# A change to a kernel

A Trainium2 kernel in Tile. Each change is traced through the code before it is run; then its result is given, and at the end why.

## The inputs

From the reference program:

~~~python
D_MODEL = 2048
BATCH = 1
SEQ = 256
DEPTH = 1
MIX_WIDTH = D_MODEL
RWKV_WIDTH = MIX_WIDTH // 2
RWKV_HEAD = 64
RWKV_HEADS = RWKV_WIDTH // RWKV_HEAD
DECAY_LORA = 64
AAA_LORA = 64
GATE_LORA = 160
RWKV_LN_EPS = 64e-5
ATT_WIDTH = MIX_WIDTH - RWKV_WIDTH
ATT_HEAD = 128
ATT_HEADS = ATT_WIDTH // ATT_HEAD
ATT_KV_HEADS = 2
IDX_HEADS = 16
IDX_HEAD = 64
TOPK_MAX = 256
Q_BLOCK = 128
ROPE_THETA = 500000.0
N_MEM = 256
CROSS_HEADS = 4
CROSS_HEAD = 128
D_FF = 4 * D_MODEL
NORM_EPS = 1e-5
RWKV_SPLITS = (RWKV_WIDTH, RWKV_WIDTH, RWKV_WIDTH, DECAY_LORA, AAA_LORA, GATE_LORA)
ATT_SPLITS = (ATT_WIDTH, ATT_KV_HEADS * ATT_HEAD, ATT_KV_HEADS * ATT_HEAD,
              IDX_HEADS * IDX_HEAD, IDX_HEAD, IDX_HEADS)
RWKV_COLS = sum(RWKV_SPLITS)
ATT_COLS = sum(ATT_SPLITS)
IN_COLS = RWKV_COLS + ATT_COLS
CHUNK = 64
N_META = 16
HEAD_DIM = 128
SB_HEADS = 8
FOX_HEADS = 8
SB_WIDTH = SB_HEADS * HEAD_DIM
FOX_WIDTH = FOX_HEADS * HEAD_DIM
MIX_WIDTH_2 = SB_WIDTH + FOX_WIDTH
def setup_inputs(seed=0):
    out = dict(first_inputs(seed))
    for name, value in second_inputs(seed + 1).items():
        if name != "x":
            out[name + "_2"] = value
    return out
def setup_inputs(seed=0):
    import zlib
    import numpy as np
    out = dict(_drawn_inputs(seed))
    spreads = {}
    factors = {'lnx_w': 3.428,
     'lnx_b': 3.432,
     'norm_cross': 7.908,
     'norm_mem': 5.568,
     'fox_q_gain_2': 5.643,
     'fox_k_gain_2': 6.148,
     'sb_out_gain_2': 8.11,
     'fox_out_gain_2': 13.262,
     'norm_ffn_2': 7.985}
    for name, (base, spread) in spreads.items():
        noise = np.random.default_rng([zlib.crc32(name.encode()), seed]).standard_normal(out[name].shape)
        drawn = base * np.exp(spread * noise) if base else spread * noise
        out[name] = jnp.asarray(drawn.astype(out[name].dtype))
    for name, factor in factors.items():
        out[name] = (out[name] * factor).astype(out[name].dtype)
    return out
~~~

## The kernel

This version passes the check below. Parts that the changes do not touch are left out, as marked.

~~~python
import math
from contextlib import ExitStack
import numpy as np
import concourse.bass as bass
import concourse.tile as tile
from concourse import mybir
F32 = mybir.dt.float32
F32R = mybir.dt.float32r
I32 = mybir.dt.int32
U32 = mybir.dt.uint32
AF = mybir.ActivationFunctionType
OP = mybir.AluOpType
AX = mybir.AxisListType
PSUM = bass.MemoryType.PSUM
S = 256
D = 2048
KT = D // 128
NMETA = 16
SP = S + NMETA
NEG = -1.0e30
MARK = -3.0e38
EXPH = math.exp(-0.5)
DFF = 8192
NKEY = 128
# ... lines 25 to 32 left out
    def rot(dh, half):
        m = np.zeros((128, 128), f)
        for o in range(128):
            i = o % dh
            if i < half:
                m[o + half, o] = -1
            elif i < 2 * half:
                m[o - half, o] = 1
        return m
# ... lines 42 to 90 left out
CA = ["bones", "cen", "id64", "r128", "r64", "gmask", "et1", "et2", "et4", "et8", "et16", "id32", "mtop",
      "cstart", "invf", "caus", "cbias"]
CB = ["sbbias", "tri", "foxbias", "hsel16"]
_A0 = 3360
W_COLS = [[(3072, 128)], [(_A0 + 2560, 64), (3328, 32), (_A0 + 2624, 16), (None, 16)], [(3200, 128)]]
_DSA = [[(_A0 + 1536 + 128 * _j, 128)] for _j in range(8)]
_DSA += [[(_A0 + 1024 + 128 * _j, 128)] for _j in range(4)]
_DSA += [[(_A0 + 128 * _j, 128)] for _j in range(8)]
KIND = [("lead", _j, 0) for _j in range(3)]
# ... lines 100 to 107 left out
NCOL_IN = len(W_COLS)
def _gather_cols(w, cols):
    out = []
    for tilecols in cols:
        for c0, n in tilecols:
            out.append(np.zeros((w.shape[0], n), w.dtype) if c0 is None else w[:, c0:c0 + n])
    return np.concatenate(out, 1)
def _blocks(w, order="cols", group=None):
    k, n = w.shape
    b = w.reshape(k // 128, 128, n // 128, 128)
    if group is None:
        b = b.transpose(2, 0, 1, 3).reshape(-1, 128, 128)
    else:
        kt = k // 128
        b = b.reshape(kt // group, group, 128, n // 128, 128).transpose(0, 3, 1, 2, 4).reshape(-1, 128, 128)
    return np.ascontiguousarray(b.reshape(-1, 8, 128, 128).transpose(0, 2, 1, 3))
def _pcol(v):
    return np.ascontiguousarray(np.asarray(v).reshape(-1, 128).T)
VEC = {}
# ... lines 127 to 129 left out
    def add(name, cols):
        VEC[name] = (sum(q.shape[1] for q in parts), cols.shape[1])
        parts.append(cols)
# ... lines 133 to 147 left out
def _tT(x):
    x = np.asarray(x)
    return np.ascontiguousarray(x.reshape(x.shape[0], KT, 128).transpose(2, 1, 0))
def _layout(inp):
# ... lines 152 to 170 left out
    o["w_up"] = _blocks(a["w_up"][0])
    o["w_down"] = _blocks(a["w_down"][0], group=16)
    o["meta"] = _tT(a["meta_tokens_2"])
    w2 = a["w_in_2"][0]
    fl = np.concatenate([w2[:, 7168:], w2[:, 7168:], np.zeros((D, 112), w2.dtype)], 1)
    qkv = w2[:, :6144].reshape(D, 2, 3, 8, 128).transpose(0, 1, 3, 2, 4).reshape(D, 6144)
    o["w_in2"] = _blocks(np.concatenate([qkv[:, :3072], fl, qkv[:, 3072:], w2[:, 6144:7168]], 1))
    o["w_out2"] = _blocks(a["w_out_2"][0])
    o["w_pq"] = _blocks(a["peer_w_query_2"][0])
    o["keys"] = np.ascontiguousarray(a["peer_sub_keys_2"][0].reshape(16, NKEY, 128).transpose(2, 0, 1))
    u = a["peer_u_2"][0].reshape(NKEY, NKEY, KT, 128)
    o["pu"] = np.ascontiguousarray(
        u.transpose(1, 3, 2, 0).reshape(NKEY, 128, 2, 8, 128).transpose(0, 2, 1, 3, 4)).reshape(2 * NKEY, 128, 8, 128)
    v = a["peer_v_2"][0].reshape(NKEY, NKEY, 2, 1024)
    o["pv"] = np.ascontiguousarray(v.transpose(1, 2, 0, 3)).reshape(2 * NKEY, 128, 8, 128)
    return o
INS = ["x", "mem", "pos", "vecs", "ident", "iota", "consts_a", "dups", "consts_b", "w_in", "lora", "gup", "w_kvc", "w_mix",
       "w_qc", "w_oc", "w_up", "w_down", "meta", "w_in2", "w_out2", "w_pq", "keys", "pu", "pv"]
EVERY1, EVERY2, EVERY3 = (6, 6, 7), 8, 6
QB = 4
RAW, PARTS = 4, 4
HS = [slice(0, 64), slice(64, 128)]
def _offsets(names):
    cc = _const_arrays()
    o, n = {}, 0
    for k in names:
        o[k] = (n, cc[k].shape[1])
        n += cc[k].shape[1]
    return o, n
class Kernel:
    def __init__(self, ctx, tc, io, out, vec):
        self.ctx, self.tc, self.nc, self.io, self.out = ctx, tc, tc.nc, io, out
        self.vec = vec
    def pool(self, name, bufs=1, ctx=None, **kw):
        return (ctx or self.ctx).enter_context(self.tc.tile_pool(name=name, bufs=bufs, **kw))
    def mm(self, out, l, r, start=True, stop=True):
        self.nc.tensor.matmul(out, l, r, start=start, stop=stop)
    def gtt(self, out, a, b, op):
        self.nc.gpsimd.tensor_tensor(out, a, b, op=op)
    def vtt(self, out, a, b, op):
        return self.nc.vector.tensor_tensor(out, a, b, op=op)
    def stt(self, out, a, s, b, op0, op1):
        return self.nc.vector.scalar_tensor_tensor(out, a, s, b, op0=op0, op1=op1)
    def ts(self, out, a, s1, s2, op0, op1=None):
        if op1 is None:
            self.nc.vector.tensor_scalar(out, a, s1, None, op0=op0)
        else:
            self.nc.vector.tensor_scalar(out, a, s1, s2, op0=op0, op1=op1)
    def act(self, out, a, f, **kw):
        self.nc.scalar.activation(out, a, f, **kw)
    def acp(self, out, a, **kw):
        return self.nc.scalar.activation(out, a, AF.Copy, **kw)
    def v(self, name, i):
        o, n = self.vec[name]
        return self.vecs[:, o + i:o + i + 1]
    def ps(self, name="ps"):
        return self.pps.tile([128, 512], F32, name=name, tag="ps")
    def half(self, ap, pin=False):
        with self.tc.high_priority():
            raw = self.praw.tile([128, 8, 128], F32, name="raw", tag="raw")
# ... lines 231 to 234 left out
            for q in range(0, 8, QB):
                h, l = (p.tile([128, QB, 128], F32R, name=n, tag=n) for p, n in ((self.phi, "whi"), (self.plo, "wlo")))
# ... lines 237 to 242 left out
    def block(w, b, n=1):
        t, o = w[b // QB], b % QB
        return t[:, o] if n == 1 else t[:, o:o + n].rearrange("p a b -> p (a b)")
    def linear(self, w, h0, ncol, nkt, xh, xl, n, evac, t0=0, c0=0, more=()):
        blk = h0 * 8
        cur = None
        for c in range(c0, c0 + ncol):
            p = self.ps("plin") if c in more else self.plin.tile([128, 512], F32, name="plin", tag="plin")
            nn = n(c) if callable(n) else n
            tt = t0(c) if callable(t0) else t0
            xs = slice(tt, tt + nn)
            for kt in range(nkt):
                if blk % 8 == 0 or cur is None:
                    cur = self.ahead.pop(0) if self.ahead else self.half(w[blk // 8])
                b = blk % 8
                hi, lo = (self.block(x, b) for x in cur)
                self.mm(p[:, :nn], hi, xh[:, kt, xs], kt == 0, False)
                self.mm(p[:, :nn], hi, xl[:, kt, xs], False, False)
                self.mm(p[:, :nn], lo, xh[:, kt, xs], False, kt == nkt - 1)
                blk += 1
                yield
            evac(c, p[:, :nn])
    def drive(self, dense, streams, every, pace=(), flush=True):
        every = every if isinstance(every, tuple) else (every,) * len(streams)
        for i, _ in enumerate(dense):
            now = [st for st, e in zip(streams, every) if i % e == e - 1 and st]
            if now:
                with ExitStack() as c:
                    for e in pace:
                        c.enter_context(self.tc.issue_after(self.last[e].ins))
                    for st in now:
                        self.step(st)
        while flush and any(streams):
            for st in streams:
                self.step(st)
    def lin(self, *a, **kw):
        for _ in self.linear(*a, **kw):
            pass
    @staticmethod
    def step(st):
        while st:
            try:
                next(st[0])
                return
            except StopIteration:
                st.pop(0)
    def split(self, hi, lo, src, scale=None):
        if scale is None:
            self.acp(hi, src)
            self.vtt(lo, src, hi.bitcast(F32), OP.subtract)
        else:
            self.acp(hi, src, scale=scale)
            self.stt(lo, src, scale, hi.bitcast(F32), OP.mult, OP.subtract)
    def rsqrt(self, y, x, scale=None, eps=None, floor=None):
        sh = list(x.shape)
        v = self.psm.tile([128, 8], F32, name="rsv", tag="rsv", bufs=4)[:sh[0], :sh[1]]
        h = self.psm.tile([128, 8], I32, name="rsh", tag="rsh", bufs=4)[:sh[0], :sh[1]]
        t = self.psm.tile([128, 8], F32, name="rst", tag="rst", bufs=4)[:sh[0], :sh[1]]
# ... lines 301 to 306 left out
        for _ in range(3):
# ... lines 308 to 310 left out
    def colsum(self, srcs, n):
        p = self.ps("pcs")
        for b in range((n + 127) // 128):
            m = min(128, n - 128 * b)
            for i, s in enumerate(srcs):
                self.mm(p[:m, b:b + 1], s[:, 128 * b:128 * b + m], self.ones[:, 0:1], i == 0, i == len(srcs) - 1)
        return p
    def bcast(self, dst, r, n, o=0):
        q = self.ps("pbc")
        for b in range((n + 127) // 128):
            m = min(128, n - 128 * b)
            self.mm(q[:, 128 * b:128 * b + m], r[:m, b:b + 1].to_broadcast([m, 128]), self.ident[:m, :m])
        self.nc.vector.tensor_copy(dst, q[:, :n])
    def small(self, name, n=2):
        return self.psm.tile([128, n], F32, name=name, tag="sm%d" % n, bufs=4)
    def run(self):
        nc, ctx = self.nc, self.ctx
        per = self.pool("per")
        self.ident = per.tile([128, 128], F32, name="ident")
        nvec = self.io["vecs"].shape[1]
        self.vecs = per.tile([128, nvec], F32, name="vecs")
        self.ones = per.tile([128, 128], F32, name="ones")
        nc.vector.memset(self.ones, 1.0)
        self.halfpi = per.tile([128, 1], F32, name="halfpi")
# ... lines 335 to 349 left out
        ts = []
# ... lines 351 to 365 left out
    def squares(self, t, acc, first, pool=False):
        if pool:
            self.gtt(t, t, t, OP.mult)
        else:
            self.act(t, t, AF.Square)
        if first:
            self.vtt(acc, t[:, 0:2], t[:, 2:4], OP.add)
        else:
            self.vtt(t[:, 0:2], t[:, 0:2], t[:, 2:4], OP.add)
            self.gtt(acc, acc, t[:, 0:2], OP.add)
    def inv_rms(self, dst, acc, eps):
        r = self.small("ldr")
        with self.tc.high_priority():
            p = self.colsum([acc[:, 0], acc[:, 1]], S)
            self.rsqrt(r, p[:, 0:2], 1.0 / D, eps)
            self.bcast(dst, r, S)
    def block1(self, c0):
# ... lines 383 to 392 left out
        ca = cp.tile([128, wid], F32, name="ca")
        C = {n: ca[:, o:o + w] for n, (o, w) in off.items()}
        self.C = C
        xh = xp.tile([128, KT, S], F32R, name="xh", tag="xh")
        xl = xp.tile([128, KT, S], F32R, name="xl", tag="xl")
        rx = ph.tile([128, S], F32, name="rx")
# ... lines 399 to 402 left out
        xacc = ph.tile([128, 2, S], F32, name="xacc")
        def xtile(q):
            tag, bufs = (("AR", 2), ("AR", 2), ("G2", 1), ("TM", 1))[q]
            return fr.tile([128, 4, S], F32, name="xq", tag=tag, bufs=bufs)
        self.load_norm(self.io["x"], "norm_mix", xh, xl, rx, 1e-5, xacc, self.io["w_in"], xtile)
        lora = fr.tile([128, 1024], F32, name="lora", tag="G1")
        gup = cp.tile([128, 1024], F32, name="gup")
        gupt = cp.tile([128, 1024], F32, name="gupt")
        th = gupt[0:64, 0:S]
        C["dup"], C["rdup"] = gupt[0:64, S:S + 128], gupt[0:64, S + 128:2 * S]
        def loads():
            for n, some in zip((2, 1, 1), (((lora, "lora", 0, 128),), ((ca, "consts_a", 0, 128),),
                                    ((gup, "gup", 0, 128), (gupt[0:64, S:2 * S], "dups", 0, 64), (gupt[64:96], "gup", 128, 160)))):
                for _ in range(n):
                    yield
                with self.tc.issue_after(self.load.ins):
                    for t, src, r0, r1 in some:
                        nc.sync.dma_start(t, self.io[src][r0:r1])
        self.gup, self.gupt = gup, gupt
        self.sga = kvp.tile([128, 8, S], F32, name="sga", tag="kv")
        self.aa = ph.tile([128, 8, S], F32, name="aa")
        self.yr = yp.tile([128, 8, S], F32, name="yr")
        pz = [cp.tile([128, S + 1], F32, name=f"pz{i}") for i in range(3)]
        for t in pz:
            nc.gpsimd.memset(t[:, 0:1], 0.0)
        def shift(c, p, dst):
            z = pz[c % 3]
            self.vtt(z[:, 1:], p, rx, OP.mult)
            d = fr.tile([128, S], F32, name="shd", tag="shd", bufs=2)
            self.gtt(d, z[:, 0:S], z[:, 1:], OP.subtract)
            return self.stt(dst, d, self.v("mu", c), z[:, 1:], OP.mult, OP.add)
        L = ph.tile([128, S], F32, name="L")
        M = ph.tile([128, S], F32, name="M")
        sM = ph.tile([128, S], F32, name="sM")
        XG = ph.tile([128, S], F32, name="XG")
# ... lines 438 to 453 left out
        def evac(c, p):
            kind, g, q = KIND[c]
            if kind == "dsa":
                self.dsa_evac(g, p)
            elif kind == "rwkv":
                w, j = divmod(q, 2)
                if q == 0:
                    hold(("y", g - 2))
                    cur["AR"] = fr.tile([128, 2, 2, S], F32, name="AR", tag="AR", bufs=2)
                if j == 0 and w:
                    hold(("kv", g - 1))
                    cur["KV"[w - 1]] = fr.tile([128, 2, S], F32, name="KV"[w - 1], tag="KV"[w - 1])
                shift(c, p, cur["AR"][:, j, 1] if w == 0 else cur["KV"[w - 1]][:, j])
                if q == 5:
                    rs.append(self.rwkv_group(g, cur["AR"], cur["K"], cur["V"], fr))
            elif g == 0:
                self.first = shift(c, p, L)
                self.act(th, L[0:64], AF.Tanh)
                ds.append(loads())
                ds.append(low_rank())
                ds.append(self.tables())
            elif g == 1:
                shift(c, p, M)
                self.act(sM[64:96], M[64:96], AF.Sigmoid)
                ds.append(self.dsa_ki())
            else:
                shift(c, p, XG)
                self.act(XG, XG, AF.Sigmoid)
        def hold(what):
            while what[1] >= 0 and what not in self.ready:
                self.step(rs)
# ... lines 485 to 487 left out
        def dense():
            yield from self.linear(self.io["w_in"], 0, NCOL_IN, KT, xh, xl, S, evac, more=(2,))
            rm = ph.tile([128, S], F32, name="rm")
            kv = self.kv = kvp.tile([128, 8, S], F32, name="kv", tag="kv")
            def tile(q):
                t = self.praw.tile([128, 4, S], F32, name="xq", tag="raw")
                nc.sync.dma_start(t, self.io["mem"][:, 4 * q:4 * q + 4])
                return t
# ... lines 496 to 502 left out
            def kv_evac(c, p):
                self.acp(kv[:, c], p)
                if c < 4:
                    self.squares(tile(c), xacc, c == 0)
# ... lines 507 to 512 left out
    def inv_sqrt(self, r, x, t):
        self.act(r, x, AF.Ln)
        self.act(r, r, AF.Exp, scale=-0.5)
        self.act(t, r, AF.Square)
        self.stt(t, t, -0.5, x, OP.mult, OP.mult)
        self.stt(r, t, 1.5, r, OP.add, OP.mult)
    def rwkv_group(self, g, AR, K, V, fr):
        nc, C = self.nc, self.C
        def tl(nm, shape=(128, 2, S), tag=None, bufs=1):
            return fr.tile(list(shape), F32, name=nm, tag=tag or nm, bufs=bufs)
        def flat(t):
            return t.rearrange("p j t -> p (j t)")
        def c4(t):
            return t.rearrange("p (c t) -> p c t", t=64)
        R = AR[:, :, 1]
# ... lines 528 to 548 left out
        TM = tl("TM", [128, 4, 2, 2, 128])
        def tokens(w, src):
            p = self.ps("ptm")
            for tb in range(2):
                for j in range(2):
                    o = 256 * tb + 128 * j
                    nc.tensor.transpose(p[:, o:o + 128], src[:, j, 128 * tb:128 * tb + 128], self.ident)
            self.acp(TM[:, w].rearrange("p b j f -> p (b j f)"), p)
# ... lines 557 to 580 left out
        B = a
# ... lines 582 to 585 left out
        def tm(w, cc, tb, j, hh):
            return TM[64 * cc:64 * cc + 64, w, tb, j, 64 * hh:64 * hh + 64]
        units = [(hh, tb, j) for hh in range(2) for tb in range(2) for j in range(2)]
        def tcol(tb, cc):
            return slice(128 * tb + 64 * cc, 128 * tb + 64 * cc + 64)
# ... lines 591 to 612 left out
        def bc8(n):
            return C[n][:, None, :].to_broadcast(s32)
        def f32v(t):
            return t.rearrange("p u t -> p (u t)")
        def v32(p):
            return p[:, 0:256].rearrange("p (u t) -> p u t", u=8)
        def mm32(out, l, r):
            for u in range(8):
                for i in range(4):
                    s = slice(32 * i, 32 * i + 32)
                    self.nc.tensor.matmul(out[s, 32 * u:32 * u + 32], l[s, u], r[s, u], start=True, stop=True,
                                          tile_position=(32 * i, 32 * i))
# ... lines 625 to 627 left out
        def v8(p):
            return p.rearrange("p (u t) -> p u t", u=8)
        AKV = tl("AKV", [128, 8, 64])
        def akv():
            pak = self.ps("pak")
            for u, (hh, tb, j) in enumerate(units):
                for cc in range(2):
                    self.mm(pak[HS[cc], 64 * u:64 * u + 64], G2[HS[cc], u, 0:64], tm(3, cc, tb, j, hh))
            self.acp(AKV, v8(pak))
        beside = [lambda: gram(G2, K), lambda: None, lambda: tokens(0, AR[:, :, 0]), lambda: tokens(1, B),
                  lambda: tokens(2, K), akv, lambda: None, lambda: None]
        for b in (2, 4, 8, 16):
# ... lines 640 to 645 left out
            X = tl("X", s32)
# ... lines 647 to 655 left out
        F = tl("F", [128, 8, 64])
# ... lines 657 to 665 left out
        X = tl("X", s32)
# ... lines 667 to 684 left out
        Q = tl("Q", [128, 8, 64])
        self.acp(Q, v8(pq))
        PT = tl("PT", [128, 2, 4, 64])
        pp = [self.ps("pp"), self.ps("pp")]
        for u, (hh, tb, j) in enumerate(units):
# ... lines 690 to 703 left out
        ST = tl("ST", [128, 4, 2, 64])
        MT = tl("MT", [128, 2, 2, 64])
        pr = [self.ps("pr"), self.ps("pr")]
        def v2(p, o):
            return p[:, 128 * o:128 * o + 128].rearrange("p (j t) -> p j t", j=2)
# ... lines 709 to 750 left out
        for tb in range(2):
# ... lines 752 to 793 left out
    def dsa_begin(self, ctx, yp, ph, rx):
        nc, C = self.nc, self.C
        dp = self.dp = self.pool("dp", 1, ctx)
        self.rx = rx
        self.tab = dp.tile([128, 4, S], F32, name="tab")
        self.qq = yp.tile([128, 8, S], F32, name="qq", tag="qq")
        self.dk = dp.tile([128, 2, S], F32, name="dk")
        self.dvm = dp.tile([128, 2, 2, 128], F32, name="dvm")
        self.ki = dp.tile([128, S], F32, name="ki")
        self.mb = dp.tile([128, 384], F32, name="mb")
        self.wi = dp.tile([128, 2, 16], F32, name="wi")
    def tables(self):
        nc, C, fr = self.nc, self.C, self.fr
        posi = fr.tile([128, S], I32, name="posi", tag="rt", bufs=2)
        nc.sync.dma_start(posi, self.io["pos"].to_broadcast([128, S]))
        posf = fr.tile([128, S], F32, name="posf", tag="rt", bufs=2)
# ... lines 810 to 816 left out
        for d in range(2):
            w = fr.tile([128, 2, S], F32, name="ang", tag="tmp", bufs=2)
# ... lines 819 to 829 left out
    def dsa_ki(self):
# ... lines 831 to 838 left out
        t = fr.tile([128, S], F32, name="rt", tag="rt", bufs=2)
# ... lines 840 to 843 left out
        for tb in range(2):
# ... lines 845 to 848 left out
    def rope(self, dst, rot, d):
        q = self.ps("prt")
        self.mm(q[:, 0:S], self.C[rot], dst)
        t = self.fr.tile([128, S], F32, name="rt", tag="rt", bufs=2)
        self.vtt(t, q[:, 0:S], self.tab[:, 2 * d + 1], OP.mult)
        self.gtt(dst, dst, self.tab[:, 2 * d], OP.mult)
        self.gtt(dst, dst, t, OP.add)
    def dsa_evac(self, c, p):
        fr, (d0, d1) = self.fr, self.ds
        if c < 8:
            if c == 0:
                self.sc = fr.tile([128, 384], F32, name="sc", tag="sc")
# ... lines 861 to 867 left out
        elif c < 12:
            t = fr.tile([128, S], F32, name="dv", tag="dv", bufs=2)
# ... lines 870 to 874 left out
    def dsa_rope(self, t):
        yield
        self.rope(t, "r128", 0)
    def dsa_v(self, j, t):
        yield
        q = self.ps("pdv")
        for b in range(2):
            self.nc.tensor.transpose(q[:, 128 * b:128 * b + 128], t[:, 128 * b:128 * b + 128], self.ident)
        self.acp(self.dvm[:, :, j], q[:, 0:256].rearrange("p (b d) -> p b d", b=2))
    def dsa_index(self, c):
# ... lines 885 to 888 left out
        for hh in range(2):
# ... lines 890 to 894 left out
            r = fr.tile([128, 384], F32, name="rl", tag="rl", bufs=2)
# ... lines 896 to 902 left out
    def dsa_topk(self):
        C, nc = self.C, self.nc
        sc = self.sc
        m8 = self.dp.tile([128, 2, 8], F32, name="m8")
# ... lines 907 to 918 left out
    def dsa_head(self, h):
# ... lines 920 to 929 left out
        z = fr.tile([128, 384], F32, name="z", tag="rl", bufs=2)
        st = self.small("dst", 8)
        for tb, sl in ((0, slice(0, 128)), (1, slice(128, 384))):
# ... lines 933 to 935 left out
        for tb, sl in ((0, slice(0, 128)), (1, slice(128, 384))):
            self.act(z[:, sl], z[:, sl], AF.Exp, scale=scale, bias=st[:, 2 + tb:3 + tb], accum_out=st[:, 4 + tb:5 + tb])
        nc.vector.reciprocal(st[:, 6:8], st[:, 4:6])
        for tb, sl in ((0, slice(0, 128)), (1, slice(128, 384))):
# ... lines 940 to 944 left out
        w = fr.tile([128, 384], F32, name="pT", tag="pT", bufs=2)
# ... lines 946 to 951 left out
    def norm_tile(self, k, src, gain, xh, xl, acc, pool):
        self.split(xh, xl, src, self.v(gain, k))
        self.sq_acc(acc, src, k == 0, pool)
    def sq_acc(self, acc, src, first, pool):
        if first:
            self.gtt(acc, src, src, OP.mult)
        else:
            t = pool.tile([128, S], F32, name="sqt", tag="sqt", bufs=2)
            self.gtt(t, src, src, OP.mult)
            self.gtt(acc, acc, t, OP.add)
    def rstd(self, acc, dst, eps, dim=D):
        p = self.colsum([acc], S)
        r = self.small("rr")
        self.rsqrt(r, p[:, 0:2], 1.0 / dim, eps)
        self.bcast(dst, r, S)
        return r
    def pair(self, pool):
        return pool.tile([128, KT, SP], F32R, name="ph", tag="ph"), pool.tile([128, KT, SP], F32R, name="pl", tag="pl")
    def block1_rest(self, top, kvp, xstack, ctx, xp, xh, xl):
# ... lines 971 to 976 left out
        h = self.h = hp.tile([128, KT, S], F32, name="h")
# ... lines 978 to 985 left out
        acc = wk.tile([128, S], F32, name="acc1", tag="acc", bufs=2)
        def mix(c, p):
            self.vtt(h[:, c], p, h[:, c], OP.add)
            self.norm_tile(c, h[:, c], "norm_cross", cxh[:, c, 0:S], cxl[:, c, 0:S], acc, wk)
        self.lin(self.io["w_mix"], 0, KT, KT, xh, xl, S, mix)
        xstack.close()
        rc = wk.tile([128, S], F32, name="rc", tag="rc", bufs=2)
# ... lines 993 to 1001 left out
    def cross(self, cp, cxh, cxl, rc):
# ... lines 1003 to 1005 left out
        vm = cp.tile([128, 2, 4, 128], F32, name="vm")
# ... lines 1007 to 1011 left out
        qc = cp.tile([128, 4, S], F32, name="qc")
        oh, ol = cp.tile([128, 4, S], F32R, name="oh"), cp.tile([128, 4, S], F32R, name="ol")
        todo = [[] for _ in range(4)]
        def query(c, p):
            self.vtt(qc[:, c], p, rc, OP.mult)
            todo[c].append(head(c))
        def head(c):
# ... lines 1019 to 1023 left out
            z = cp.tile([128, 2, S], F32, name="z", tag="z", bufs=4)
# ... lines 1025 to 1039 left out
            w = cp.tile([128, 2, S], F32, name="pT", tag="pT", bufs=3)
# ... lines 1041 to 1049 left out
        acc = wk.tile([128, S], F32, name="acc2", tag="acc", bufs=2)
        def out(c, p):
            self.vtt(h[:, c], p, h[:, c], OP.add)
            self.norm_tile(c, h[:, c], "norm_mlp", self.mxh[:, c, 0:S], self.mxl[:, c, 0:S], acc, wk)
        first = [self.plin.tile([128, 512], F32, name="plin", tag="plin") for _ in range(2)] + [self.ps("pc"), self.ps("pc")]
        w = [self.half(self.io["w_oc"][i]) for i in range(2)]
        def part(c, k):
            hi, lo = (self.block(x, 4 * (c % 2) + k) for x in w[c // 2])
            p = first[c][:, 0:S]
            self.mm(p, hi, oh[:, k], k == 0, False)
            self.mm(p, hi, ol[:, k], False, False)
            self.mm(p, lo, oh[:, k], False, k == 3)
        def stages():
            for st in todo:
                self.step(st)
# ... lines 1065 to 1076 left out
        self.rm = wk.tile([128, S], F32, name="rmlp", tag="rc", bufs=2)
        self.rstd(acc, self.rm, 1e-5)
    def mlp(self, up):
        nc, h, wk = self.nc, self.h, self.wk
        U = {}
        g12 = wk.tile([128, KT], F32, name="g12")
# ... lines 1083 to 1086 left out
        acc1 = wk.tile([128, S], F32, name="acc3", tag="acc", bufs=2)
        acc2 = wk.tile([128, S], F32, name="acc4", tag="acc", bufs=2)
        def up_cols(g, c0, n):
            if c0 == 0:
                U[g] = (up.tile([128, 16, S], F32R, name="uh", tag="uh", bufs=2),
                        up.tile([128, 16, S], F32R, name="ul", tag="ul", bufs=2))
            def evac(c, p):
                t = up.tile([128, S], F32, name="ut", tag="ut", bufs=3)
                self.vtt(t, p, self.rm, OP.mult)
                s = up.tile([128, S], F32, name="us", tag="us", bufs=3)
                self.act(s, t, AF.Relu)
                self.gtt(s, s, t, OP.mult)
                self.split(U[g][0][:, c], U[g][1][:, c], s)
            self.lin(self.io["w_up"], 32 * g + 2 * c0, n, KT, self.mxh, self.mxl, S, evac, c0=c0)
        def down(g):
            def evac(c, p):
                self.vtt(h[:, c], p, h[:, c], OP.add)
                if g == 3:
                    self.sq_acc(acc1, h[:, c], c == 0, up)
                    self.acp(h[:, c], h[:, c], scale=self.v("norm_final", c))
                    self.sq_acc(acc2, h[:, c], c == 0, up)
                    self.split(self.bxh[:, c, NMETA:], self.bxl[:, c, NMETA:], h[:, c], self.v("norm_mix_2", c))
            self.lin(self.io["w_down"], 32 * g, KT, 16, U[g][0], U[g][1], S, evac)
        up_cols(0, 0, 16)
# ... lines 1111 to 1124 left out
        r1b = wk.tile([128, S], F32, name="r1b", tag="rc", bufs=2)
        self.bcast(r1b, r1, S)
        for c in range(KT):
            self.gtt(h[:, c], h[:, c], r1b, OP.mult)
    def meta_tokens(self):
        nc, wk = self.nc, self.wk
        r12 = self.r12 = wk.tile([128, SP], F32, name="r12")
        mt = wk.tile([128, KT, NMETA], F32, name="mt", tag="mt")
        nc.sync.dma_start(mt, self.io["meta"])
        msq = wk.tile([128, KT, NMETA], F32, name="msq", tag="msq")
        self.gtt(msq, mt, mt, OP.mult)
        p = self.ps("pcs")
        for k in range(KT):
# ... lines 1138 to 1146 left out
    def block2(self):
# ... lines 1148 to 1154 left out
        ca = cb.tile([128, wid], F32, name="cbt")
        nc.sync.dma_start(ca, self.io["consts_b"])
        C = self.C = {n: ca[:, o:o + w] for n, (o, w) in off.items()}
        bxh, bxl, r12 = self.bxh, self.bxl, self.r12
        rs = wk.tile([128, S], F32, name="r12s", tag="rc", bufs=2)
# ... lines 1160 to 1162 left out
        sb = mp.tile([128, 8, S], F32, name="sb")
        fo = mp.tile([128, 8, S], F32, name="fo")
        gt = mp.tile([128, 8, S], F32, name="gt")
        yh, yl = self.pair(self.pool("xxb", 1, mx, side="right"))
        acc_sb = wk.tile([128, S], F32, name="accsb", tag="acc", bufs=2)
        acc_fo = wk.tile([128, S], F32, name="accfo", tag="acc", bufs=2)
        s0, s1 = [], []
        NB = [(0, 128), (128, 128), (256, 16)]
        X16 = b2.tile([16, SP], F32, name="X16")
        B16 = b2.tile([16, SP], F32, name="B16")
        ready = set()
        def after(*what):
            yield
            while not ready.issuperset(what):
                yield
        def forget(p):
            x = X16
            e = b2.tile([16, SP], F32, name="fe", tag="fe", bufs=1)
# ... lines 1181 to 1191 left out
        def values(t):
            vm = b2.tile([128, 3, 128], F32, name="vm", tag="vm", bufs=3)
            q = self.ps("pvt")
            for i, (o, n) in enumerate(NB):
                nc.tensor.transpose(q[:n, 128 * i:128 * i + 128], t[:, o:o + n], self.ident)
            self.acp(vm[:, 0:2], q[:, 0:256].rearrange("p (b d) -> p b d", b=2))
            self.acp(vm[:16, 2], q[:16, 256:384])
            return vm
        def stick(hd, q_, k_, v_):
# ... lines 1201 to 1207 left out
            z = b2.tile([128, 416], F32, name="z", tag="z", bufs=2)
            self.vtt(z, q[:, 0:416], C["sbbias"], OP.add)
            e = b2.tile([128, 416], F32, name="e", tag="e", bufs=2)
# ... lines 1211 to 1234 left out
        def fox(hd, q_, k_, v_):
            sq = b2.tile([128, S + SP], F32, name="fsq", tag="fsq", bufs=2)
# ... lines 1237 to 1256 left out
            A16 = b2.tile([16, S], F32, name="A16", tag="A16", bufs=2)
# ... lines 1258 to 1260 left out
            z = b2.tile([128, 528], F32, name="fz", tag="fz", bufs=2)
# ... lines 1262 to 1280 left out
            w = b2.tile([128, 640], F32, name="fw", tag="fw", bufs=2)
# ... lines 1282 to 1293 left out
        def merge(acc, src, gain, o, name):
# ... lines 1295 to 1299 left out
            rb = wk.tile([128, S], F32, name="rmg", tag="rc", bufs=2)
# ... lines 1301 to 1313 left out
        def evac(c, p):
            if c == 24:
                forget(p)
            elif c < 49:
                hd, w = divmod(c - (c > 24), 3)
                nn, n0 = ((S, NMETA), (SP, 0), (SP, 0))[w]
                t = cur[w] = b2.tile([128, nn], F32, name="qkv"[w] + "_", tag="qkv"[w], bufs=3)
                self.vtt(t, p, rs if c < 24 and w == 0 else r12[:, n0:], OP.mult)
                if w == 2:
                    st = (s0, s1)[hd % 2]
                    st.append((stick if hd < 8 else fox)(hd % 8, cur[0], cur[1], t))
                    if hd == 7:
                        s2.append(merge(acc_sb, sb, "sb_out_gain_2", 0, "s"))
                    elif hd == 15:
                        s2.append(merge(acc_fo, fo, "fox_out_gain_2", 8, "f"))
            else:
                self.vtt(gt[:, c - 49], p, r12[:, NMETA:], OP.mult)
                ready.add(("g", c - 49))
        s2 = []
        def ntok(c):
            return S if c > 48 or (c != 24 and (c - (c > 24)) % 3 == 0) else SP
# ... lines 1335 to 1338 left out
        acc = wk.tile([128, S], F32, name="acc5", tag="acc", bufs=2)
        self.pxh, self.pxl = self.pair(self.xa)
        def out(c, p):
            self.vtt(h[:, c], p, h[:, c], OP.add)
            self.norm_tile(c, h[:, c], "norm_ffn_2", self.pxh[:, c, 0:S], self.pxl[:, c, 0:S], acc, wk)
        self.lin(self.io["w_out2"], 0, KT, KT, yh, yl, S, out)
        self.rf = self.xa.tile([128, S], F32, name="rf")
# ... lines 1346 to 1348 left out
        with ExitStack() as c:
            tp = self.pool("tp", 1, c)
            for tb in range(2):
                for q in range(4):
                    p = self.ps("pht")
                    for k in range(4):
                        nc.tensor.transpose(p[:, 128 * k:128 * k + 128],
                                            h[:, 4 * q + k, 128 * tb:128 * tb + 128], self.ident)
                    t = tp.tile([128, 512], F32, name="ht", tag="ht", bufs=2)
                    self.acp(t, p)
                    nc.sync.dma_start(self.hd[tb][:, 512 * q:512 * q + 512], t)
        self.hstack.close()
    def experts_in(self):
        nc = self.nc
        es = ExitStack()
        sp = self.sp = self.pool("sp", 1, es)
        ap = self.pool("ap", 1, es)
        rf = self.rf
        self.iota = self.ones
        nc.sync.dma_start(self.iota, self.io["iota"])
        self.TI, self.TJ = (sp.tile([128, S], F32, name=n) for n in ("TI", "TJ"))
        self.TG = [x[:, :, S:SP] for x in (self.pxh, self.pxl)]
        def slot(name):
            return ap.tile([128, 32, S], F32, name=name, tag="A", bufs=4)
        s1, s2, s3 = (slot(n).rearrange("p c t -> p (c t)") for n in ("s1", "s2", "s3"))
        qx = s1[:, 0:4096].rearrange("p (c t) -> p c t", t=S)
        scv = s1[:, 4096:8192].rearrange("p (b c n) -> p b c n", b=2, n=NKEY)
        keys = s2[:, 0:2048].rearrange("p (c n) -> p c n", n=NKEY)
        nc.sync.dma_start(keys, self.io["keys"])
        pq = {}
        def query(c, p):
            self.vtt(qx[:, c], p, rf, OP.mult)
            if c % 4 == 0:
                pq[0], pq[1] = self.ps("psc"), self.ps("psc")
            for tb in range(2):
                self.mm(pq[tb][:, 128 * (c % 4):128 * (c % 4) + 128], qx[:, c, 128 * tb:128 * tb + 128], keys[:, c])
                if c % 4 == 3:
                    self.acp(scv[:, tb, c - 3:c + 1], pq[tb].rearrange("p (c n) -> p c n", c=4))
        self.lin(self.io["w_pq"], 0, KT, KT, self.pxh, self.pxl, S, query)
        A = self.A = {}
        built = self.built = [0]
        def expert(c, p):
            k, i = divmod(c, 32)
            if k not in A:
                A[k] = slot(f"A{k}")
            n = built[0]
            t = sp.tile([128, S], F32, name="et", tag="et", bufs=2)
            self.vtt(t, p, rf, OP.mult)
            if n < S:
                self.act(A[k][:, i, n:], t[:, n:], AF.Gelu)
            if n:
                self.act(t[:, :n], t[:, :n], AF.Gelu)
                self.gtt(A[k][:, i, :n], t[:, :n], A[k][:, i, :n], OP.mult)
            self.ndone = c + 1
        self.ndone = 0
        self.drive(self.linear(self.io["pu"], 0, NKEY, KT, self.pxh, self.pxl, S, expert),
                   [[self.choose(0, scv[:, 0], s2[:, 2048:4096], s2[:, 4096:8192]),
                     self.choose(1, scv[:, 1], s3[:, 2048:4096], s3[:, 4096:8192]), self.gates(slot)]], EVERY3, (1,))
        self.rstack.close()
        return es
    def gates(self, slot):
        nc, sp, A, iota = self.nc, self.sp, self.A, self.iota
        for k in range(4):
            if k not in A:
                A[k] = slot(f"A{k}")
        n = 2
        def add(o, p):
            g = sp.tile([128, n, 128], F32, name="G", tag="G", bufs=1)
            self.acp(g, p[:, :, 0])
            self.vtt(g, g, p[:, :, 1], OP.add)
            g = g.rearrange("p t j -> p j t")
            for k in range(4):
                d = min(max(self.ndone - 32 * k, 0), 32)
                a = A[k][:, :, o:o + n]
                if d:
                    self.gtt(a[:, :d], a[:, :d], g[:, 32 * k:32 * k + d], OP.mult)
                if d < 32:
                    nc.gpsimd.tensor_copy(a[:, d:], g[:, 32 * k + d:32 * k + 32])
            self.built[0] = o + n
        old = None
        tg = [x.bitcast(F32) for x in self.TG]
        for t0 in range(0, S, n):
            yield
            Pt = sp.tile([128, n, 128], F32R, name="Pt", tag="Pt", bufs=2)
            Qt = [sp.tile([128, 2, 128], F32R, name="Qt", tag="Qt", bufs=3) for _ in range(n)]
            for t in range(n):
                o = slice(t0 + t, t0 + t + 1)
                self.ts(Pt[:, t], iota, self.TI[:, o], None, OP.is_equal)
                a, b = divmod(t0 + t, 16)
                for i in range(2):
                    self.ts(Qt[t][:, i], iota, self.TJ[:, o], tg[i][:, a, b:b + 1], OP.is_equal, OP.mult)
            yield
            p = self.ps("pG").rearrange("p (t i j) -> p t i j", t=n, i=2)
            for t in range(n):
                self.mm(p[:, t], Pt[:, t], Qt[t])
            if old:
                add(*old)
            old = (t0, p)
        yield
        add(*old)
    def choose(self, tb, sc, buf, big):
        nc = self.nc
        pos = [0]
        def tk(n):
            pos[0] += n
            return buf[:, pos[0] - n:pos[0]]
        v16 = tk(256).rearrange("p (c k) -> p c k", k=16)
        i16 = tk(256).bitcast(U32).rearrange("p (c k) -> p c k", k=16)
        for c in range(16):
            yield
            for r in range(2):
                o = slice(8 * r, 8 * r + 8)
                nc.vector.max(v16[:, c, o], sc[:, c])
                nc.vector.max_index(i16[:, c, o], v16[:, c, o], sc[:, c])
                if r == 0:
# ... lines 1464 to 1466 left out
        nc.vector.tensor_copy(i16f, i16)
        vp = v16.rearrange("p (h w) k -> p h w k", w=2)
        ip = i16f.rearrange("p (h w) k -> p h w k", w=2)
        cand = big[:, 0:2048].rearrange("p (h a b) -> p h a b", a=16, b=16)
        eq = big[:, 2048:4096].rearrange("p (h a b) -> p h a b", a=16, b=16)
        sh = [128, 8, 16, 16]
        self.gtt(cand, vp[:, :, 0, :, None].to_broadcast(sh), vp[:, :, 1, None, :].to_broadcast(sh), OP.add)
        bv = tk(128).rearrange("p (h k) -> p h k", k=16)
        bj = tk(128).bitcast(U32).rearrange("p (h k) -> p h k", k=16)
# ... lines 1476 to 1485 left out
        for w in range(2):
            yield
            s = tk(128).bitcast(U32).rearrange("p (h k) -> p h k", k=16)
            if w == 0:
                self.ts(s, bj, 4, None, OP.logical_shift_right)
            else:
                self.ts(s, bj, 15, None, OP.bitwise_and)
            sf = tk(128).rearrange("p (h k) -> p h k", k=16)
            nc.vector.tensor_copy(sf, s)
            self.vtt(eq, sf[:, :, :, None].to_broadcast(sh), self.iota[:, None, None, 0:16].to_broadcast(sh), OP.is_equal)
            yield
            self.gtt(eq, eq, ip[:, :, w, None, :].to_broadcast(sh), OP.mult)
            yield
            x = tk(128)
            nc.vector.tensor_reduce(x.rearrange("p (h k) -> p h k", k=16), eq, axis=AX.X, op=OP.add)
            out.append(x)
        yield
        g = tk(128).rearrange("p (h k) -> p h k", k=16)
        self.vtt(g, bv, bv[:, :, 0:1].to_broadcast([128, 8, 16]), OP.subtract)
        self.act(g, g, AF.Exp)
        sm = tk(16)
        nc.vector.tensor_reduce(sm[:, 0:8], g, axis=AX.X, op=OP.add)
        nc.vector.reciprocal(sm[:, 8:16], sm[:, 0:8])
        self.vtt(g, g, sm[:, 8:16][:, :, None].to_broadcast([128, 8, 16]), OP.mult)
        out.append(g.rearrange("p h k -> p (h k)"))
        yield
        p = self.ps("ptk")
        for i, x in enumerate(out):
            nc.tensor.transpose(p[:, 128 * i:128 * i + 128], x, self.ident)
        ts = slice(128 * tb, 128 * tb + 128)
        for i, t in enumerate((self.TI, self.TJ)):
            self.acp(t[:, ts], p[:, 128 * i:128 * i + 128])
        o = slice(8 * tb, 8 * tb + 8)
        self.split(self.TG[0][:, o], self.TG[1][:, o], p[:, 256:384].rearrange("p (a b) -> p a b", b=16))
    def experts_out(self, es):
        nc, A = self.nc, self.A
        with ExitStack() as c:
            vp = self.pool("vp", 2, c)
            op = self.pool("op", 1, c)
            acc = self.pool("acc", 1, c, space=PSUM)
            P = [[acc.tile([128, 512], F32, name=f"o{b}{d}") for d in range(4)] for b in range(2)]
            for j in range(NKEY):
                w = A[j // 32][:, j % 32]
                with self.tc.high_priority():
                    wh, wl = vp.tile([128, S], F32R, name="wh"), vp.tile([128, S], F32R, name="wl")
                    self.split(wh, wl, w)
                for hf in range(2):
                    hi, lo = self.half(self.io["pv"][2 * j + hf])
                    first, last = j == 0, j == NKEY - 1
                    for d in range(2):
                        for b in range(2):
                            ts = slice(128 * b, 128 * b + 128)
                            for l, r, st, en in ((wh, hi, first, False), (wh, lo, False, False), (wl, hi, False, last)):
                                self.mm(P[b][2 * hf + d], l[:, ts], self.block(r, 4 * d, 4), st, en)
            res = op.tile([128, 2, D], F32, name="res")
            nc.sync.dma_start(res, self.hd.rearrange("b p d -> p b d"))
            for b in range(2):
                for d in range(4):
                    r = res[:, b, 512 * d:512 * d + 512]
                    self.vtt(r, P[b][d], r, OP.add)
                    nc.sync.dma_start(self.out[128 * b:128 * b + 128, 512 * d:512 * d + 512], r)
        es.close()
def kernel(**inputs):
# ... lines 1549 to 1553 left out
    for name in INS:
        a = np.ascontiguousarray(lay[name])
        arrays[f"in_{name}_dram"] = a
        io[name] = nc.dram_tensor(f"in_{name}_dram", a.shape, mybir.dt.from_np(a.dtype), kind="ExternalInput").ap()
    out = nc.dram_tensor("out_0_dram", (S, D), F32, kind="ExternalOutput").ap()
# ... lines 1559 to 1564 left out
~~~

## The check

Each version is built for the chip and then run in the instruction-level simulator with its race detector on. The run must end, and the outputs must be finite and agree with the reference within bounds. A version can fail by a data race, a semaphore race, a deadlock, NaN or inf, wrong values, a read of memory that it has not written, or a refusal by the build. The simulator fills memory that was never written with NaN and refuses most reads of bytes that still belong to an earlier tile. Tile gives a tile its slot at its first write; tiles of one tag take their slots in the order in which the code first writes them, while other ready work may be reordered; a deadlock over slots is found when the kernel is built.

## Change 1, to the kernel above

~~~diff
--- before.py
+++ after.py
@@ -187,6 +187,7 @@
 INS = ["x", "mem", "pos", "vecs", "ident", "iota", "consts_a", "dups", "consts_b", "w_in", "lora", "gup", "w_kvc", "w_mix",
        "w_qc", "w_oc", "w_up", "w_down", "meta", "w_in2", "w_out2", "w_pq", "keys", "pu", "pv"]
 EVERY1, EVERY2, EVERY3 = (6, 6, 7), 8, 6
+ZW = 512
 QB = 4
 RAW, PARTS = 4, 4
 HS = [slice(0, 64), slice(64, 128)]
@@ -1097,6 +1098,7 @@
                 self.act(s, t, AF.Relu)
                 self.gtt(s, s, t, OP.mult)
                 self.split(U[g][0][:, c], U[g][1][:, c], s)
+                self.zeros(1)
             self.lin(self.io["w_up"], 32 * g + 2 * c0, n, KT, self.mxh, self.mxl, S, evac, c0=c0)
         def down(g):
             def evac(c, p):
@@ -1107,6 +1109,17 @@
                     self.sq_acc(acc2, h[:, c], c == 0, up)
                     self.split(self.bxh[:, c, NMETA:], self.bxl[:, c, NMETA:], h[:, c], self.v("norm_mix_2", c))
             self.lin(self.io["w_down"], 32 * g, KT, 16, U[g][0], U[g][1], S, evac)
+        self.gd = self.tc.dram_tile([NKEY * NKEY * S, 1], F32, name="gd")
+        zero = up.tile([128, ZW], F32, name="zero")
+        nc.vector.memset(zero, 0.0)
+        zrows = self.gd.rearrange("(n p f) o -> n p (f o)", p=128, f=ZW)
+        self.nzero = 0
+        def zeros(n):
+            for _ in range(n):
+                if self.nzero < zrows.shape[0]:
+                    self.tc.keep_in_program_order(nc.sync.dma_start(zrows[self.nzero], zero))
+                    self.nzero += 1
+        self.zeros = zeros
         up_cols(0, 0, 16)
         for g in range(4):
             if g < 3:
@@ -1366,8 +1379,14 @@
         rf = self.rf
         self.iota = self.ones
         nc.sync.dma_start(self.iota, self.io["iota"])
-        self.TI, self.TJ = (sp.tile([128, S], F32, name=n) for n in ("TI", "TJ"))
-        self.TG = [x[:, :, S:SP] for x in (self.pxh, self.pxl)]
+        self.EI = [sp.tile([128, 128], U32, name=f"EI{b}") for b in range(2)]
+        self.GT = [sp.tile([128, 128], F32, name=f"GT{b}") for b in range(2)]
+        t = sp.tile([128, 128], F32, name="dg")
+        self.tokc = sp.tile([128, 2], F32, name="tokc")
+        self.vtt(t, self.ident, self.iota, OP.mult)
+        nc.vector.tensor_reduce(self.tokc[:, 0:1], t, axis=AX.X, op=OP.add)
+        self.ts(self.tokc[:, 1:2], self.tokc[:, 0:1], 128.0, None, OP.add)
+        self.chosen = set()
         def slot(name):
             return ap.tile([128, 32, S], F32, name=name, tag="A", bufs=4)
         s1, s2, s3 = (slot(n).rearrange("p c t -> p (c t)") for n in ("s1", "s2", "s3"))
@@ -1386,66 +1405,28 @@
                     self.acp(scv[:, tb, c - 3:c + 1], pq[tb].rearrange("p (c n) -> p c n", c=4))
         self.lin(self.io["w_pq"], 0, KT, KT, self.pxh, self.pxl, S, query)
         A = self.A = {}
-        built = self.built = [0]
         def expert(c, p):
             k, i = divmod(c, 32)
             if k not in A:
                 A[k] = slot(f"A{k}")
-            n = built[0]
-            t = sp.tile([128, S], F32, name="et", tag="et", bufs=2)
+            t = sp.tile([128, S], F32, name="et", tag="et", bufs=3)
             self.vtt(t, p, rf, OP.mult)
-            if n < S:
-                self.act(A[k][:, i, n:], t[:, n:], AF.Gelu)
-            if n:
-                self.act(t[:, :n], t[:, :n], AF.Gelu)
-                self.gtt(A[k][:, i, :n], t[:, :n], A[k][:, i, :n], OP.mult)
-            self.ndone = c + 1
-        self.ndone = 0
+            self.act(A[k][:, i], t, AF.Gelu)
         self.drive(self.linear(self.io["pu"], 0, NKEY, KT, self.pxh, self.pxl, S, expert),
                    [[self.choose(0, scv[:, 0], s2[:, 2048:4096], s2[:, 4096:8192]),
-                     self.choose(1, scv[:, 1], s3[:, 2048:4096], s3[:, 4096:8192]), self.gates(slot)]], EVERY3, (1,))
+                     self.choose(1, scv[:, 1], s3[:, 2048:4096], s3[:, 4096:8192])], [self.scatter()]], EVERY3, (1,))
         self.rstack.close()
         return es
-    def gates(self, slot):
-        nc, sp, A, iota = self.nc, self.sp, self.A, self.iota
-        for k in range(4):
-            if k not in A:
-                A[k] = slot(f"A{k}")
-        n = 2
-        def add(o, p):
-            g = sp.tile([128, n, 128], F32, name="G", tag="G", bufs=1)
-            self.acp(g, p[:, :, 0])
-            self.vtt(g, g, p[:, :, 1], OP.add)
-            g = g.rearrange("p t j -> p j t")
-            for k in range(4):
-                d = min(max(self.ndone - 32 * k, 0), 32)
-                a = A[k][:, :, o:o + n]
-                if d:
-                    self.gtt(a[:, :d], a[:, :d], g[:, 32 * k:32 * k + d], OP.mult)
-                if d < 32:
-                    nc.gpsimd.tensor_copy(a[:, d:], g[:, 32 * k + d:32 * k + 32])
-            self.built[0] = o + n
-        old = None
-        tg = [x.bitcast(F32) for x in self.TG]
-        for t0 in range(0, S, n):
-            yield
-            Pt = sp.tile([128, n, 128], F32R, name="Pt", tag="Pt", bufs=2)
-            Qt = [sp.tile([128, 2, 128], F32R, name="Qt", tag="Qt", bufs=3) for _ in range(n)]
-            for t in range(n):
-                o = slice(t0 + t, t0 + t + 1)
-                self.ts(Pt[:, t], iota, self.TI[:, o], None, OP.is_equal)
-                a, b = divmod(t0 + t, 16)
-                for i in range(2):
-                    self.ts(Qt[t][:, i], iota, self.TJ[:, o], tg[i][:, a, b:b + 1], OP.is_equal, OP.mult)
-            yield
-            p = self.ps("pG").rearrange("p (t i j) -> p t i j", t=n, i=2)
-            for t in range(n):
-                self.mm(p[:, t], Pt[:, t], Qt[t])
-            if old:
-                add(*old)
-            old = (t0, p)
-        yield
-        add(*old)
+    def scatter(self):
+        for tb in range(2):
+            while tb not in self.chosen:
+                yield
+            for s in range(128):
+                yield
+                i = self.nc.gpsimd.indirect_dma_start(
+                    self.gd, bass.IndirectOffsetOnAxis(self.EI[tb][:, s:s + 1], 0), self.GT[tb][:, s:s + 1], None)
+                self.tc.declare_no_dep(i.ins, group="gates", reason="equal places get equal values")
+                self.tc.add_to_no_dep_group("gates", i.ins)
     def choose(self, tb, sc, buf, big):
         nc = self.nc
         pos = [0]
@@ -1507,16 +1488,24 @@
         nc.vector.tensor_reduce(sm[:, 0:8], g, axis=AX.X, op=OP.add)
         nc.vector.reciprocal(sm[:, 8:16], sm[:, 0:8])
         self.vtt(g, g, sm[:, 8:16][:, :, None].to_broadcast([128, 8, 16]), OP.mult)
-        out.append(g.rearrange("p h k -> p (h k)"))
-        yield
-        p = self.ps("ptk")
-        for i, x in enumerate(out):
-            nc.tensor.transpose(p[:, 128 * i:128 * i + 128], x, self.ident)
-        ts = slice(128 * tb, 128 * tb + 128)
-        for i, t in enumerate((self.TI, self.TJ)):
-            self.acp(t[:, ts], p[:, 128 * i:128 * i + 128])
-        o = slice(8 * tb, 8 * tb + 8)
-        self.split(self.TG[0][:, o], self.TG[1][:, o], p[:, 256:384].rearrange("p (a b) -> p a b", b=16))
+        g = g.rearrange("p h k -> p (h k)")
+        e = out[0]
+        self.stt(e, out[0], 128.0, out[1], OP.mult, OP.add)
+        yield
+        n = 16
+        sh = [128, n, 128]
+        m = [big[:, 2048 * i:2048 * i + 2048].rearrange("p (a b) -> p a b", b=128) for i in range(2)]
+        for q in range(128 // n):
+            same = m[q % 2]
+            self.vtt(same, e[:, n * q:n * q + n, None].to_broadcast(sh), e[:, None, :].to_broadcast(sh), OP.is_equal)
+            yield
+            self.gtt(same, same, g[:, None, :].to_broadcast(sh), OP.mult)
+            yield
+            nc.vector.tensor_reduce(self.GT[tb][:, n * q:n * q + n], same, axis=AX.X, op=OP.add)
+        yield
+        self.ts(e, e, float(S), self.tokc[:, tb:tb + 1], OP.mult, OP.add)
+        nc.vector.tensor_copy(self.EI[tb], e)
+        self.chosen.add(tb)
     def experts_out(self, es):
         nc, A = self.nc, self.A
         with ExitStack() as c:
@@ -1524,9 +1513,13 @@
             op = self.pool("op", 1, c)
             acc = self.pool("acc", 1, c, space=PSUM)
             P = [[acc.tile([128, 512], F32, name=f"o{b}{d}") for d in range(4)] for b in range(2)]
+            table = self.gd.rearrange("(i j t) o -> i j (t o)", j=NKEY, t=S)
             for j in range(NKEY):
                 w = A[j // 32][:, j % 32]
                 with self.tc.high_priority():
+                    g = vp.tile([128, S], F32, name="g", tag="g", bufs=4)
+                    nc.sync.dma_start(g, table[:, j])
+                    self.gtt(w, w, g, OP.mult)
                     wh, wl = vp.tile([128, S], F32R, name="wh"), vp.tile([128, S], F32R, name="wl")
                     self.split(wh, wl, w)
                 for hf in range(2):
~~~

### Trace

1. Hunks in order.
- `ZW = 512`: a new constant.
- `up_cols.evac`: adds `self.zeros(1)`, one sync-queue DMA per up column.
- `mlp`: DRAM tile `gd` [128·128·256, 1]; SBUF tile `zero` [128, 512] in pool `up`; view `zrows`; counter `nzero`.
- `experts_in` head: `TI`, `TJ`, `TG` go; `EI[2]` (U32), `GT[2]`, `dg`, `tokc` come in pool `sp`.
- `expert`, `drive`: Gelu straight into `A`; tag `et` gets 3 bufs; `gates` (tags G, Pt, Qt, PSUM `pG`) goes; a second stream `scatter` issues 256 indirect DMAs into `gd` with `declare_no_dep`.
- `choose` tail: transposes go; index `e`, duplicate sums through `big`, writes to `GT`, `EI`, `chosen`.
- `experts_out`: loads `table[:, j]` into tag `g` (4 bufs) and multiplies `w` on GpSimd.

2. Is all of `gd` zeroed? It holds 4,194,304 elements, and 4,194,304 / (128·512) = 64 rows. The loop after `up_cols(0, 0, 16)` is partly left out. `down(g)` reads all 16 columns of `U[g]` for four groups, so `evac` runs 4 × 16 = 64 times. Trip 1 writes `zrows[0]`, trip 33 `zrows[32]`, trip 64 `zrows[63]`. `self.zeros = zeros` and the memset stand before the first `up_cols`. The counts match, and the rows are disjoint.

3. Space. Pool `up` grows by 2 KiB per partition. The total in that phase cannot be formed from the printed lines. Pool `sp` loses TI/TJ 2, G 1, Pt 2, Qt 3 = 8 KiB and gains EI 1, GT 1, `dg` 0.5, `et` 1 = 3.5 KiB plus `tokc`. Pool `vp` gains 4 KiB. A refusal for space stays a small open possibility in `up` only.

4. `tokc`. `self.vtt(t, self.ident, self.iota, OP.mult)` follows the DMA into `self.iota`. The kernel compares `iota` along the free axis with key indices, so column c holds c. The row sum is then p, and column 1 is p + 128. These are the token numbers of partition p in blocks 0 and 1. All operands are fp32 SBUF on VectorE.

5. Index arithmetic. `e = out[0]·128 + out[1]`, then `e·256 + tokc`. The largest value is 16383·256 + 255 = 4,194,303, the last element of `gd`. It lies below 2^24, the bound under which the Trainium skill, "VectorE: DVE Perf Modes", calls integer values exact in fp32. The cast into `EI` loses nothing, and no offset leaves the tensor.

6. Does the layout match the old gates? Before, `Pt` (from `TI` = `out[0]`) was the stationary operand, so i went to partitions and j = `out[1]` picked the column of `A`. Now `"(i j t) o -> i j (t o)"` with `table[:, j]` gives partition i and free t, multiplied into `A[j // 32][:, j % 32]`. At j = 0, 64 and 127 this is A0[:,0], A2[:,0], A3[:,31]. Both orientations agree. Each load is 128 runs of 1 KiB.

7. Duplicate sums. `m[0]` covers the bytes of `cand` and `m[1]` those of `eq`; both are dead once `bv`, `bj` and `out` exist. For q = 0, 3, 7 the reduce writes `GT[:, 0:16]`, `[48:64]`, `[112:128]`. All 128 columns are written before `self.chosen.add(tb)`. Two slots with equal `e` reduce identical rows, so they hold identical bits. The old matmul summed duplicates the same way. `e` is overwritten only after the last compare, and these accesses are tracked by Tile.

8. Slots of tag `A` (4 bufs: s1, s2, s3, A0). The dense stream has 128·16 = 2048 steps, so each side stream gets 341 steps. The printed yields of `choose` are 16 + 6 + 1 + 1 + 16 + 1 = 41, plus those in the left-out lines. A1 is first written at dense step 528, side step 88. By then s2 is finished if `choose(0)` takes under 88 steps, and s1 is free after 16 steps of `choose(1)`. A2 (step 176) and A3 (step 264) come after both. `gates` took no `A` slot ahead that is now missing, since `expert` allocates each one. No cycle over slots shows.

9. Does `scatter` end? It idles until `chosen` holds 0, issues 128 DMAs, finds 1 chosen by then, and issues 128 more: about 60 + 256 steps. The `flush` loop steps both streams if any remain. `EI` and `GT` are written in trace order before their first read. The issuing engine is GpSimd, the one for indirect DMA, and both data operands are fp32. Inside one DMA each partition has its own t, so the 128 destinations are unique.

10. Are two scatters ordered? Each one names `self.gd` as destination. Then `declare_no_dep(i.ins, group="gates", ...)` drops its edges to the group, and `add_to_no_dep_group` adds it. So DMA s waits on no completion of DMAs 0 to s−1. The Trainium skill, "DMA: Bandwidth & Descriptors", states that DMAs on one queue start in order but an earlier write may still be pending when a later one completes, and that only the completion semaphore orders them. The shared GpSimd queue closes nothing.

11. Do two scatters touch the same bytes? The 16 slots of one head are distinct (i, j) pairs, but eight heads choose independently. A token has 8128 − 8·120 = 7168 cross-head pairs over 16,384 experts, about 0.44 coincidences per token and about 110 over 256 tokens. The change's own duplicate sum and its reason text presume such cases. Each is two DMAs writing the same four bytes of `gd` without a wait. Equal values keep the result right, but they do not order the writes. Whether the race detector excuses a pair declared in this way, the Trainium skill does not say.

12. Edges around the group. The zero DMAs and the `table[:, j]` loads are not members, so the declaration does not remove their edges. A load at j = 0 needs all 256 scatters complete, not just the last one; the printed lines leave that to Tile's tracking of `gd`. A gap there would also be an unordered DRAM access, the same class as step 11.

13. Removed waits and neighbours. With `gates` gone, `A` is written by ScalarE alone and then multiplied in place on GpSimd before `split`, all on tracked tiles. `pxh[:, :, S:SP]` is now never written, and `linear` reads only `0:S`. The new GpSimd multiply works partition by partition.

14. Weighing. Counts, bounds, layout and slots close, so wrong values, NaN and deadlock are unlikely. A space refusal in `up` would come earliest but rests on no printed total. The fault that the printed lines do show is the set of unordered writes to the same elements of `gd`, present on every schedule. The version passes only if the detector honours the declaration. The forecast is a data race in DRAM among the scatter DMAs.

Verdict before the run: it fails with a data race (chance of passing: 37 in 100).

### Result

The version failed with a data race.

~~~text
RaceCondition: Single-core race (core 0)
WRITE(gd_9608) without proper synchronization with prior op WRITE(gd_9608) that updates DMASW7_49 to 64, but this WRITE only waited on DMASW7_49 >= 48. Both are SDMA packets (numbered per (queue, engine) ring, over the whole run, in the order their producers registered them): prior is packet #31 on SWDGE queue 0 (qPoolDynamic) engine 6; current is packet #37 on SWDGE queue 0 (qPoolDynamic) engine 6: same ring (engine 6), but no packet from #31 up to (not including) #37 carries DMB or WB, and a bit on the later packet itself orders nothing before it. Remedy: DMB or WB on the earlier packet (or  [cut]
Prior Instruction I-29665 :  PL DMACopy wait:S[DMASW7_49]>=48 out=[dt.float32@gd_9608_set:[[1, 4194304], [1, 1]]] in=[dt.float32@GT0_25640_set+31:[[128, 128], [1, 1]], dt.uint32@EI0_25638_set+31:[[128, 128], [1, 1]], R[Pool_last_index_29663]] queue=qPoolDynamic mode=Copy oob_is_err=True cce_op=AluOpType.bypass single_packet=False ant_dge_precooked=False  update:S[DMASW7_49]+=16
Current Instruction I-29850 :  PL DMACopy wait:S[DMASW5_49]>=64 out=[dt.float32@gd_9608_set:[[1, 4194304], [1, 1]]] in=[dt.float32@GT0_25640_set+37:[[128, 128], [1, 1]], dt.uint32@EI0_25638_set+37:[[128, 128], [1, 1]], R[Pool_last_index_29848]] queue=qPoolDynamic mode=Copy oob_is_err=True cce_op=AluOpType.bypass single_packet=False ant_dge_precooked=False  update:S[DMASW5_49]+=16
~~~

## Trying a fix

Steps 10 and 11: slots 31 and 37 of `GT0`/`EI0` (heads 1 and 2) collide in `gd`. The current scatter waits on DMASW5 >= 64, not DMASW7's 64. The cut remedy aside, dropping `declare_no_dep` and its group restores completion waits for every pair.

~~~diff
--- before.py
+++ after.py
@@ -1424,8 +1424,6 @@
             for s in range(128):
                 yield
-                i = self.nc.gpsimd.indirect_dma_start(
+                self.nc.gpsimd.indirect_dma_start(
                     self.gd, bass.IndirectOffsetOnAxis(self.EI[tb][:, s:s + 1], 0), self.GT[tb][:, s:s + 1], None)
-                self.tc.declare_no_dep(i.ins, group="gates", reason="equal places get equal values")
-                self.tc.add_to_no_dep_group("gates", i.ins)
     def choose(self, tb, sc, buf, big):
         nc = self.nc
~~~

Every scatter names all of `gd` as output, so Tile should make each wait for its predecessor's completion, and the loads of `table[:, j]` follow the last of 256. Counts, tiles and yields stay the same, so space and slots should not change. The extra waits stand on the Pool queue but depend only on earlier DMAs, so no cycle appears. The remaining risk is a later fault that this race hid, in the loads or the values. Chance of passing: 80 in 100.

The patched version passed the check.

The run confirms that restored ordering of the scatters clears the race; the message names the pair, slots 31 and 37, but does not print the element at which they met, so their collision at one element is read from the pair; the patched version was not run on a chip. The patch cures the fault but orders more than needed: slots of one head, and of the two token blocks, name different elements. It gives up the overlap between scatters. The feared later fault did not show.

## Why change 1 failed

Within one ring, as across engines, a write after an earlier write is not ordered; the Trainium skill, "DMA: Bandwidth & Descriptors", names the completion semaphore as the ordering. Before the change, `gates` worked in tiles that Tile tracked, with no DRAM table. The duplicate sum gives both copies identical bits, and nothing reads `gd` between them, so on a chip either order leaves the same value; likely only the checker objects.

The trace in hindsight. Steps 10 and 11 decided it. Step 10 went too far in saying that DMA s waits on no completion of an earlier one. The message shows slot 31 waiting for `DMASW7_49>=48` and slot 37 for `DMASW5_49>=64`; these counts fit eight semaphores used in turn, each DMA waiting for the one eight slots back. Step 11's claim that each coincidence is two writes without a wait then likely holds only for slots fewer than eight apart, such as 31 and 37. Step 8 miscounted slightly: A2 and A3 are first written at dense steps 1040 and 1552, side steps 173 and 258, not 176 and 264; its conclusion stands.

The first result settles step 11's doubt: the detector does not excuse a declared pair. It also settles steps 3 and 8: the build accepted space and slots. The patched version keeps `zeros` and `experts_out` unchanged and passes, so step 12's gap does not show there. Steps 2, 4 and 8 rested on left-out lines (the `up_cols` calls, the contents of `iota`, the yields); step 11's 110 coincidences assumed uniform choices.

To carry over. When a change declares DMAs independent, check whether two of them can write the same bytes. If they can, this check wants the later write ordered after the earlier one, as a wait on the earlier DMA's completion does, directly or through another wait, even when both carry the same value and share a queue.
